# A change to a kernel

A Trainium2 kernel in raw Bass. Each change is traced through the code before it is run; then its result is given, and at the end why.

## The inputs

From the reference program:

~~~python
D_MODEL = 1024
BATCH = 1
SEQ = 256
DEPTH = 1
HEAD_DIM = 64
RWKV_HEADS = 12
RWKV_WIDTH = RWKV_HEADS * HEAD_DIM
DECAY_LORA = 64
ICLR_LORA = 64
GATE_LORA = 128
ATTN_GROUPS = ((128, 1), (512, 4), (2048, 16))
HEADS_PER_GROUP = 4
ATTN_HEADS = HEADS_PER_GROUP * len(ATTN_GROUPS)
ATTN_WIDTH = ATTN_HEADS * HEAD_DIM
ATTN_OUT_WIDTH = HEADS_PER_GROUP * HEAD_DIM
ATTN_BLOCK = 128
ROPE_THETA = 10000.0
D_FF = -(-8 * D_MODEL // (3 * 256)) * 256
SHIFT_WIDTH = 3 * RWKV_WIDTH + DECAY_LORA + ICLR_LORA + GATE_LORA
IN_WIDTH = SHIFT_WIDTH + 3 * ATTN_WIDTH + 2 * D_MODEL
NORM_EPS = 1e-6
GN_EPS = 64e-5
DEPTH_2 = 2
N_META = 16
BLOCK = 128
N_PAD = BLOCK - N_META
FOX_HEADS = 8
FOX_HEAD_DIM = D_MODEL // 16
FOX_WIDTH = FOX_HEADS * FOX_HEAD_DIM
GLA_HEADS = 4
GLA_WIDTH = D_MODEL // 2
GLA_DV = GLA_WIDTH // GLA_HEADS
GLA_DK = GLA_DV // 2
GLA_KWIDTH = GLA_HEADS * GLA_DK
GLA_GATE_RANK = 16
GLA_GATE_TEMP = 16.0
D_FF_2 = ((8 * D_MODEL // 3 + 127) // 128) * 128
def setup_inputs(seed=0):
    out = dict(first_inputs(seed))
    for name, value in second_inputs(seed + 1).items():
        if name != "x":
            out[name + "_2"] = value
    return out
def setup_inputs(seed=0):
    import zlib
    import numpy as np
    out = dict(_drawn_inputs(seed))
    spreads = {}
    factors = {'w2': 8.0,
     'lnx_b': 4.845,
     'g_gla_out_2': 11.777,
     'g_post_ffn1_2': 3.055,
     'g_pre_ffn2_2': 4.045,
     'g_post_ffn2_2': 5.836,
     'b_f_2': 46.968,
     'g_post_mix_2': 3.161}
    for name, (base, spread) in spreads.items():
        noise = np.random.default_rng([zlib.crc32(name.encode()), seed]).standard_normal(out[name].shape)
        drawn = base * np.exp(spread * noise) if base else spread * noise
        out[name] = __import__('jax').numpy.asarray(drawn.astype(out[name].dtype))
    for name, factor in factors.items():
        out[name] = (out[name] * factor).astype(out[name].dtype)
    return out
~~~

## The kernel

This version passes the check below. Parts that the changes do not touch are left out, as marked.

~~~python
from contextlib import ExitStack
import numpy as np
import concourse.bass as bass
from concourse import mybir
F32 = mybir.dt.float32
F32R = mybir.dt.float32r
ALU = mybir.AluOpType
ACT = mybir.ActivationFunctionType
AX = mybir.AxisListType.X
P = 128
D = 1024
KT = D // P
SEQ = 256
META = 16
TOK = META + SEQ
HD = 64
EPS = 1e-6
# ... lines 18 to 30 left out
GLA_C = 68
GLA_N = TOK // GLA_C
# ... lines 33 to 64 left out
    at, cols = {}, 0
# ... lines 66 to 68 left out
        at[name] = (cols, n)
# ... lines 70 to 73 left out
        at[name] = (cols, n)
# ... lines 75 to 86 left out
def constants():
    c = np.zeros((P, CONST_COLS), np.float32)
    def put(name, a):
        at, n = CONST[name]
# ... lines 91 to 103 left out
    for g, (window, dil) in enumerate(GROUPS):
        before, diag = q + P - k, q - k
# ... lines 106 to 121 left out
    g = np.arange(GLA_C)
# ... lines 123 to 125 left out
class Panel:
# ... lines 127 to 131 left out
    def ahead2(self):
        return Panel(self.half + 1, self.par)
# ... lines 134 to 148 left out
def allocate(k, nc, ctx):
    where = [16512]
    def at(name, shape, dt=F32, offset=None):
# ... lines 152 to 160 left out
    def chain(start, *items):
        out = []
        for name, shape, *dt in items:
            t, start = at(name, shape, dt[0] if dt else F32, offset=start)
            out.append(t)
        return out, start
# ... lines 167 to 173 left out
    k.root = fixed("root", [P, TOK])
    k.rstd = fixed("rstd", [P, TOK])
    norm_at = where[0]
    k.sq = fixed("sq", [P, 2, TOK])
# ... lines 178 to 185 left out
    k.eps = fixed("eps", [P, 2])
    k.warm = fixed("warm", [P, 8])
# ... lines 188 to 194 left out
    (k.a_hi, k.a_lo, k.sig, k.t_ff, k.a_ff, k.g_ff), end = chain(
# ... lines 196 to 199 left out
    (k.w3_hi, k.w3_lo), end = chain(third_at, ("w3_hi", [P, IN_K * P], F32R), ("w3_lo", [P, IN_K * P], F32R))
    assert end <= top
    k.scale = k.ssum
    (k.p_in, k.gates, k.c1), qkv_at = chain(
        arena, ("p_in", [P, SHIFT_TILES, SEQ + 1]), ("gates", [P, 16, SEQ]), ("c1", [P, RT, SEQ]))
    (k.qkv,), late = chain(qkv_at, ("qkv", [P, 18, SEQ]))
    ada_at = top - 4 * ADA_PRELOADED * ADA_K * P
    (k.ada_first,), end = chain(ada_at, ("ada_first", [P, ADA_PRELOADED, ADA_K * P]))
    k.ada_slot = k.ada_first[:, ADA_FIRST, :]
    assert h_end - 4 * KT * TOK <= ada_at and late <= ada_at + 4 * ADA_FIRST * ADA_K * P
    (k.qs, k.kz), end = chain(h_at, ("qs", [P, 3, SEQ]), ("kz", [P, 3, 2, SEQ]),)
    (k.vs, k.vz, k.s_att), end = chain(
        end, ("vs", [P, 3, SEQ]), ("vz", [P, 3, 2, 2, P]), ("s_att", [P, 2, 3, SEQ]))
    (k.rt1, k.rt2), _ = chain(norm_at, ("rt1", [P, 2, SEQ]), ("rt2", [P, 2, SEQ]))
    assert end <= h_end, (end, h_end)
    (k.p_att, k.pt_att, k.st_att), att_end = chain(
        late, ("p_att", [P, 2, 3, SEQ]), ("pt_att", [P, 2, 6, P]), ("st_att", [P, 2, 4]))
    assert att_end <= late + 4 * 2 * RT * SEQ + 96
    (k.bon, k.gate, k.tmp), end = chain(
        qkv_at, ("bon", [P, RT, SEQ]), ("gate", [P, RT, SEQ]), ("tmp", [P, RT, SEQ]))
    assert end <= late
    (k.beta, k.kap), rest = chain(late, ("beta", [P, RT, SEQ]), ("kap", [P, RT, SEQ]))
    (k.sw, k.kk, k.reset, k.w2p, k.a2p), end2 = chain(
        h_at, ("sw", [P, RT, SEQ]), ("kk", [P, RT, SEQ]), ("reset", [P, SEQ]), ("w2p", [P, RW]), ("a2p", [P, RW]))
    (k.g2,), end2 = chain(end2, ("g2", [P, RW]))
    assert end2 <= h_end
    (k.pc, k.yb_keep), rest = chain(rest, ("pc", [P, RT, NCH]), ("yb_keep", [P, 2, SEQ]))
# ... lines 227 to 232 left out
    for name, shape in names:
        (made[name],), place = chain(place, (name, shape))
    assert place <= h_end, (place, h_end)
    h_place = place
    place = rest
    for name, shape in (("qbt", st), ("qkt", st), ("au", bd), ("bet_bd", bd), ("bet_st", st), ("kat_bd", bd),
                        ("vt_bd", bd)):
        (made[name],), place = chain(place, (name, shape))
    assert place <= top, (place, top)
    place = qkv_at + 2 * 4 * RT * SEQ
    for name, shape in (("w_bd", bd), ("u_bd", bd), ("f_st", st), ("n_st", st)):
        (made[name],), place = chain(place, (name, shape))
    assert place <= late, (place, late)
    place = norm_at
    for name, shape in (("vt_st", st), ("u_st", st), ("m_bd", bd), ("s_st", [P, CHUNK]), ("s_bd", [P, 3, P])):
        (made[name],), place = chain(place, (name, shape))
# ... lines 249 to 251 left out
    for name, t in made.items():
        (second[name],), place = chain(place, (name + "_2nd", list(t.shape)))
    assert place <= 16512 + 4 * 6 * FT * P, place
    k.m = (made, second)
    (k.sel, k.per_head), end = chain(norm_end - 4 * (RT * 32 + SEQ), ("sel", [P, RT * 32]), ("per_head", [32, SEQ]))
    (k.spread,), _ = chain(h_end - 4 * RT * P, ("spread", [32, RT * P]))
    assert end2 <= h_end - 4 * RT * P and h_place <= h_end - 4 * RT * P
    (k.y1_hi, k.y1_lo), end = chain(arena, ("y1_hi", [P, KT, SEQ], F32R), ("y1_lo", [P, KT, SEQ], F32R))
    assert end <= arena + 4 * SHIFT_TILES * (SEQ + 1)
    (k.p2, k.y_hi, k.y_lo), mix_at = chain(
        arena, ("p2", [P, 40, TOK]), ("y_hi", [P, KT, TOK], F32R), ("y_lo", [P, KT, TOK], F32R))
    (k.small, k.wal, k.gcum), end = chain(mix_at, ("small", [P, TOK]), ("wal", [P, 256]), ("gcum", [P, 2, TOK]))
    (k.gst, k.cum, k.lf), end = chain(end, ("gst", [P, 2, 3, GLA_N]), ("cum", [P, TOK]), ("lf", [P, TOK]))
    (k.e1, k.e2, k.gr_), rest = chain(end, ("e1", [P, 2, TOK]), ("e2", [P, 2, TOK]), ("gr_", [P, 4, TOK]))
    (k.fvz, k.fpt, k.fstat, k.fy), rest = chain(
        rest, ("fvz", [P, 2, 3, 2, P]), ("fpt", [P, 2, 3, P]), ("fstat", [P, 2, 4]), ("fy", [P, TOK]))
    assert rest <= top, (rest, top)
    f_at = h_end - 4 * KT * TOK
    (k.fkz, k.fs, k.fp), rest = chain(
        f_at, ("fkz", [P, 2, 2, TOK]), ("fs", [P, 2, TOK]), ("fp", [P, 2, TOK]))
    assert rest <= h_end, (rest, h_end)
    (k.sel8, k.chl), rest = chain(norm_at, ("sel8", [CUM_ROWS, 8, P], F32R), ("chl", [CUM_ROWS, TOK], F32R))
    assert rest <= norm_end
    def spare(i):
        return 16512 + 4 * (i * FT * P + IN_K * P)
    spare_size = 4 * (FT - IN_K) * P
    k.g = ({}, {})
    place_f, place_norm, place_e = f_at, norm_at, end
    for s in range(2):
        g = k.g[s]
        (g["vt"],), place_f = chain(place_f, (f"gla_vt{s}", [GLA_C, GLA_N, 2, P]))
# ... lines 283 to 293 stand in the diff
    k.mb = ctx.enter_context(nc.psum_tensor("mb", [P, 4, 512], F32))
    k.stat = k.mb[:, 3, 0:TOK]
def semaphores(k, sem):
    k.landed = (sem("landed0"), sem("landed1"))
    k.ada_first_landed = [sem(f"ada_first_landed{i}") for i in range(ADA_PRELOADED)]
    k.ada_landed = [sem(f"ada_landed{i}") for i in range(ADA_MORE)]
# ... lines 300 to 313 left out
    k.sq_ready = sem("sq_ready")
# ... lines 315 to 318 left out
    k.root_ready = sem("root_ready")
# ... lines 320 to 394 left out
    k.gz_ready = sem("gz_ready")
    k.gexp_ready = sem("gexp_ready")
    k.gla_copy = sem("gla_copy")
    k.gla_tok = sem("gla_tok")
    k.gla_tok_evac = sem("gla_tok_evac")
# ... lines 400 to 406 stand in the diff
    k.gla_root = sem("gla_root")
    k.wh_y = sem("wh_y")
    k.gyh_ready = sem("gyh_ready")
    k.y_ready = sem("y_ready")
    k.settled = sem("settled")
# ... lines 412 to 425 left out
    k.meta_zero = sem("meta_zero")
# ... lines 427 to 442 left out
def const(k, name, rows=slice(0, P)):
    at, n = CONST[name]
    return k.const[rows, at:at + n]
def vec(k, name, t=0, layer=None, n=1, rows=slice(0, P)):
    at = VEC[name][0]
# ... lines 448 to 475 left out
    W = slice(META, TOK)
# ... lines 477 to 505 left out
def split_hi(k, act, p, size):
    for par in (0, 1):
        if par == p.par:
            act.wait_ge(k.landed[par], p.landed())
    act.wait_ge(k.panel_done, p.count(1))
    k.nc.scalar.activation(k.w_hi[:, p.par, 0:size * P], k.land[:, p.par, 0:size * P],
                           ACT.Copy).then_inc(k.hi_ready, 1)
# ... lines 513 to 516 left out
def split_hi_third(k, act, p, size):
    act.wait_ge(k.landed[p.par], p.landed())
    k.nc.scalar.activation(k.w3_hi[:, 0:size * P], k.land[:, p.par, 0:size * P], ACT.Copy).then_inc(k.hi_ready, 1)
# ... lines 520 to 523 left out
def ahead(fn, k, eng, p, nxt, size):
    if nxt is not None:
        fn(k, eng, p.ahead2(), size if nxt == "same" else nxt)
# ... lines 527 to 541 left out
def pe_project_z(k, pe, b, start, count, tiles, W, loop=0):
    n = W.stop - W.start
    done = 0
    def square_sum():
        nonlocal done
        pe.wait_ge(k.sq_ready, z_squares(b) + done + 1)
        moving = k.sq[:, 0, W] if done == 0 else k.f[:, done - 1, W]
        r = k.nc.tensor.matmul(k.mb[:, 2, 0:n], k.mean_ones[:, :], moving, start=done == 0, stop=done == KT)
        done += 1
# ... lines 551 to 556 stand in the diff
            last = tile_mm(k, k.acc[:, 2 * p.par + o, 0:n], p.par, o * KT + t, k.h_hi[:, t, W], k.h_lo[:, t, W],
                           t == 0, t == KT - 1)
        if t == KT - 1:
            last.then_inc(k.panel_done, 1)
        if t >= SUMS_BEHIND:
            square_sum()
    while done < KT:
        square_sum()
    square_sum().then_inc(k.z_sums, 1)
# ... lines 566 to 573 left out
def pe_project(k, pe, start, count, tiles, W, loop=0, ready=None):
# ... lines 575 to 594 left out
def dve_ada(k, dve, slot, src, sums_done):
# ... lines 596 to 598 left out
    for t in range(KT):
# ... lines 600 to 603 left out
        else:
            k.nc.vector.scalar_tensor_tensor(out, w[:, t], c, out, ALU.mult, ALU.add)
        if t % 4 == 3:
            dve.drain()
    k.nc.vector.tensor_tensor(sums, sums, more, ALU.add)
    dve.drain()
    k.nc.vector.tensor_tensor(sums[:, 0], sums[:, 0], sums[:, 1], ALU.add).then_inc(k.ada_products, 1)
# ... lines 611 to 613 left out
        last = k.nc.tensor.matmul(k.mb[:, 2, bass.ds(n * 2 + o, 1)], k.sq_post[:, 2 * slot, o * P:(o + 1) * P],
                                  k.mean_ones[:, 0:1], start=True, stop=True)
# ... lines 616 to 624 left out
def dve_mod(k, dve, first, n):
    k.nc.vector.scalar_tensor_tensor(k.mod[:, first:first + n], k.mb[:, 2, first:first + n], float(D),
                                     vec(k, "b_ada", first, n=n), ALU.mult, ALU.add)
# ... lines 628 to 650 left out
def pe_down(k, pe, start, W, first, loop=0):
# ... lines 652 to 656 left out
        last = tile_mm(k, k.acc[:, 2 * p.par, 0:n], p.par, t, k.a_hi[:, t, W], k.a_lo[:, t, W],
                       t == 0, t == FT - 1)
# ... lines 659 to 666 left out
def pe_branches(k, pe, start, W, y_hi, y_lo, first, loop=0, ready=None):
# ... lines 668 to 691 left out
def act_root(k, W):
    k.nc.scalar.activation(k.root[:, W], k.mb[:, 3, 0:W.stop - W.start], ACT.Sqrt,
                           bias=k.eps[:, 0:1]).then_inc(k.root_ready, 1)
def dve_rstd(k, dve, n, W):
    dve.wait_ge(k.root_ready, n + 1)
    k.nc.vector.reciprocal(k.rstd[:, W], k.root[:, W])
    dve.drain()
def act_pre_sums(k, act, i, W, updates=None):
    for t in range(KT):
# ... lines 701 to 703 left out
        k.nc.scalar.activation(k.sq[:, t % 2, W], k.x[:, t, W], ACT.Square).then_inc(k.sq_ready, 1)
    act.wait_ge(k.sq_used, i * KT + (KT + 2))
    act_root(k, W)
def act_pre(k, act, i, W, shift=None, updates=None):
    act_pre_sums(k, act, i, W, updates)
    act_pre_split(k, act, i, W, shift)
def act_pre_split(k, act, i, W, shift=None):
    for t in range(KT):
        act.wait_ge(k.n_ready, i * KT + (t + 1))
        if shift is None:
            r = k.nc.scalar.activation(k.h_hi[:, t, W], k.f[:, t, W], ACT.Copy)
# ... lines 715 to 717 left out
def dve_pre(k, dve, i, W, gain, shift=None):
    dve_rstd(k, dve, i * 2, W)
    dve_pre_apply(k, dve, i, W, gain, shift)
def dve_pre_apply(k, dve, i, W, gain, shift=None):
# ... lines 722 to 726 left out
    for t in range(KT):
# ... lines 728 to 735 left out
        else:
            r = v.scalar_tensor_tensor(k.h_lo[:, t, W], k.f[:, t, W], shift(t), hh, ALU.add, ALU.subtract)
        r.then_inc(k.hl_ready, 1)
def pe_pre(k, pe, i, W):
    for t in range(KT):
        pe.wait_ge(k.sq_ready, i * KT + (t + 1))
        k.nc.tensor.matmul(k.mb[:, 3, 0:W.stop - W.start], k.mean_ones[:, :], k.sq[:, t % 2, W],
                           start=t == 0, stop=t == KT - 1).then_inc(k.sq_used, 1)
def act_products(k, act, i, start, tiles, W, size, nxt, loop=0):
    n = W.stop - W.start
    def one(t, p, ahead_size):
        act.wait_ge(k.panel_done, p.count(3))
        for o in range(tiles):
            k.nc.scalar.activation(k.sq_post[:, 2 * p.par + o, W], k.acc[:, 2 * p.par + o, 0:n],
                                   ACT.Square).then_inc(k.sq_post_ready, 1)
        ahead(split_hi, k, act, p, ahead_size, size)
    section(act, start, KT // tiles, one, loop, nxt)
def dve_products(k, dve, i, start, tiles, W, size, nxt, loop=0):
    n = W.stop - W.start
    v = k.nc.vector
    def one(idx, p, ahead_size):
        dve.wait_ge(k.panel_done, p.count(3))
        for o in range(tiles):
# ... lines 759 to 762 left out
            r = v.tensor_tensor(k.ssum[:, W], k.ssum[:, W], k.sq_post[:, 2 * p.par + o, W], ALU.add)
# ... lines 764 to 768 left out
def dve_post(k, dve, i, W, gain, late=None, loop=0):
# ... lines 770 to 772 left out
    for t in range(0, KT, 2):
# ... lines 774 to 776 left out
        for u in (t, t + 1):
            v.tensor_tensor(k.x[:, u, W], k.x[:, u, W], k.f[:, u, W], ALU.add).then_inc(k.x_ready, 1)
# ... lines 779 to 784 left out
def pe_stat_z(k, pe, b, start, tiles, W, loop=0):
    stat = k.mb[:, 3, 0:W.stop - W.start]
    last = Panel.of(start + KT // tiles - 1, loop)
# ... lines 788 to 794 left out
def act_products_z(k, act, b, start, tiles, W, size, nxt, loop=0):
    n = W.stop - W.start
    count = KT // tiles
    def one(t, p, ahead_size):
        act.wait_ge(k.panel_done, p.count(3))
# ... lines 800 to 811 stand in the diff
    count = KT // tiles
    v = k.nc.vector
    v.memset(k.ssum[:, :], 0.0)
    dve.drain()
    def one(idx, p, ahead_size):
        dve.wait_ge(k.panel_done, p.count(3))
        for o in range(tiles):
# ... lines 819 to 823 left out
            if idx < count - 1:
                v.tensor_tensor(k.ssum[:, W], k.ssum[:, W], k.sq_post[:, 2 * p.par + o, W], ALU.add)
            dve.drain()
        if ahead_size == "same":
            split_lo(k, dve, p.ahead2(), size)
        elif ahead_size == "next":
            v.drain().then_inc(k.sums_ready, 1)
# ... lines 831 to 848 stand in the diff
    act.wait_ge(k.z_sums, b)
    a(k.scale[:, W], k.mb[:, 2, 0:W.stop - W.start], ACT.Sqrt).then_inc(k.scale_root, 1)
def dve_z(k, dve, b, W, gain, start, size, loop=0):
    v = k.nc.vector
    def u(g):
        s = slice(*g)
        v.tensor_tensor(k.x[:, s, W], k.x[:, s, W], over(k.root[:, W], g[1] - g[0]), ALU.mult)
    def z(g):
        s = slice(*g)
        v.tensor_tensor(k.x[:, s, W], k.x[:, s, W], k.f[:, s, W], ALU.add).then_inc(k.z_ready, g[1] - g[0])
    def rest(t):
        dve.wait_ge(k.hh_ready, (b + 1) * KT + (t + 1))
        v.scalar_tensor_tensor(k.h_lo[:, t, W], k.x[:, t, W], gain(t), k.h_hi[:, t, W].bitcast(F32), ALU.mult,
                               ALU.subtract).then_inc(k.hl_ready, 1)
    dve.wait_ge(k.root_ready, b + 3)
    if b == 1:
        dve.wait_ge(k.meta_zero, 1)
    u(Z_GROUPS[0])
    dve.drain()
    z(Z_GROUPS[0])
# ... lines 869 to 889 stand in the diff
    dve.wait_ge(k.scale_root, b)
    k.nc.vector.reciprocal(k.scale[:, W], k.scale[:, W])
    dve.drain()
def dve_undo_root(k, W, half):
    n = (W.stop - W.start) // 2
    c = slice(W.start + half * n, W.start + (half + 1) * n)
    k.nc.vector.reciprocal(k.rstd[:, c], k.root[:, c])
def dve_undo(k, W, t):
    k.nc.vector.tensor_tensor(k.x[:, t, W], k.x[:, t, W], k.rstd[:, W], ALU.mult)
def act_gate_up_z(k, act, i, start, W, nxt, loop=0):
    z = i - 1
    a = k.nc.scalar.activation
    def rounded(t):
        act.wait_ge(k.a_ready, z * FT + (t + 1))
        a(k.a_hi[:, t, W], k.a_ff[:, t % 2, W], ACT.Copy).then_inc(k.ah_ready, 1)
    def sigmoid(t):
        act.wait_ge(k.t1_ready, z * FT + (t + 1))
        a(k.sig[:, t % 2, W], k.t_ff[:, t % 2, W], ACT.Sigmoid).then_inc(k.sig_ready, 1)
    for t in range(GU):
# ... lines 909 to 917 stand in the diff
        sigmoid(t)
        if t > 0:
            rounded(t - 1)
def dve_gate_up_z(k, dve, b, i, start, W, nxt, loop=0):
    n = W.stop - W.start
    v = k.nc.vector
    c = k.scale[:, W]
    z = i - 1
    def scaled(t, p):
        dve.wait_ge(k.panel_done, p.count(3))
        v.tensor_tensor(k.t_ff[:, t % 2, W], k.acc[:, 2 * p.par, 0:n], c, ALU.mult).then_inc(k.t1_ready, 1)
        v.tensor_tensor(k.g_ff[:, t % 2, W], k.acc[:, 2 * p.par + 1, 0:n], c, ALU.mult).then_inc(k.acc_free, 1)
# ... lines 930 to 935 left out
    def rest(t):
        dve.wait_ge(k.ah_ready, i * FT + (t + 1))
        v.tensor_tensor(k.a_lo[:, t, W], k.a_ff[:, t % 2, W], k.a_hi[:, t, W].bitcast(F32),
                        ALU.subtract).then_inc(k.al_ready, 1)
    for t in range(GU):
        p = Panel.of(start + t, loop)
        scaled(t, p)
        if t > 0:
            product(t - 1)
        if t == GU - 1:
            dve.drain()
            rest(t - 2)
            dve.drain()
            product(t)
            rest(t - 1)
            split_lo(k, dve, p.ahead2(), nxt)
            rest(t)
            continue
        if t > 0:
            split_lo(k, dve, p.ahead2(), GU_K if t < GU - 2 else nxt)
        if t > 1:
            rest(t - 2)
# ... lines 958 to 962 left out
def act_gate_up(k, act, i, start, W, nxt, loop=0):
    n = W.stop - W.start
    def one(t, p, ahead_size):
        act.wait_ge(k.panel_done, p.count(3))
        k.nc.scalar.activation(k.sig[:, p.par, W], k.acc[:, 2 * p.par, 0:n], ACT.Sigmoid).then_inc(k.sig_ready, 1)
        ahead(split_hi, k, act, p, ahead_size, GU_K)
        act.wait_ge(k.acc_free, p.count(3))
        k.nc.scalar.activation(k.a_hi[:, bass.ds(t, 1), W].rearrange("p a n -> p (a n)"), k.a_ff[:, p.par, W],
                               ACT.Copy).then_inc(k.ah_ready, 1)
    section(act, start, GU, one, loop, nxt)
def dve_gate_up(k, dve, i, start, W, nxt, loop=0):
# ... lines 974 to 989 left out
def act_ffn(k, act, i, gu, down, post, W, nxt, loop=0):
# ... lines 991 to 999 left out
def dve_ffn(k, dve, i, gu, down, post, W, gain, nxt, loop=0):
# ... lines 1001 to 1012 left out
def pe_ffn(k, pe, i, pre, gu, down, W, nxt, loop=0):
    if i == 0:
        pe_pre(k, pe, pre, W)
        pe_project(k, pe, gu, GU, 2, W, loop, ready=(k.hl_ready, pre * KT))
# ... lines 1017 to 1023 left out
def act_ahead_only(k, act, start, count, size, nxt, loop=0):
    section(act, start, count, lambda t, p, s: ahead(split_hi, k, act, p, s, size), loop, nxt, unrolled=True)
def act_copy_out(k, act, start, count, tiles, dst, n, size, nxt, loop=0, signal=None):
    def one(i, p, ahead_size):
        ahead(split_hi, k, act, p, ahead_size, size)
        act.wait_ge(k.panel_done, p.count(3))
        k.nc.scalar.activation(dst(i), k.acc[:, 2 * p.par:2 * p.par + tiles, 0:n], ACT.Copy).then_inc(k.acc_free, 1)
# ... lines 1031 to 1033 left out
def dve_copy_out(k, dve, start, count, tiles, dst, n, size, nxt, loop=0):
    def one(i, p, ahead_size):
        dve.wait_ge(k.panel_done, p.count(3))
        k.nc.vector.tensor_tensor(dst(i), k.acc[:, 2 * p.par:2 * p.par + tiles, 0:n], over(k.scale[:, 0:n], tiles),
# ... lines 1038 to 1040 left out
    section(dve, start, count, one, loop, nxt, unrolled=True)
def dve_merge(k, dve, i, start, n, ga, gb, W, nxt, loop=0):
    v = k.nc.vector
    def one(t, p, ahead_size):
# ... lines 1045 to 1048 left out
        v.tensor_tensor(k.sq_post[:, p.par, 0:n], k.upd[:, 0, 0:n], k.upd[:, 1, 0:n],
                        ALU.add).then_inc(k.merged, 1)
# ... lines 1051 to 1058 left out
def act_merge(k, act, i, start, n, W, nxt, loop=0):
    def one(t, p, ahead_size):
        ahead(split_hi, k, act, p, ahead_size, AB_K)
        act.wait_ge(k.merged, i * KT + (t + 1))
        k.nc.scalar.activation(k.h_hi[:, bass.ds(t, 1), W].rearrange("p a n -> p (a n)"),
                               k.sq_post[:, p.par, 0:n], ACT.Copy).then_inc(k.yh_ready, 1)
# ... lines 1065 to 1069 left out
HALVES = (slice(0, HD), slice(HD, P))
def att_transposed(k, h, i, n):
    if i < 4:
        bank, at = (k.mb[:, 0, :], k.acc[:, 3, :])[h], i * P
    else:
        bank, at = k.mb[:, 3, :], (2 * h + i - 4) * P
    return bank[:, at:at + n * P]
def pool_att(k, pool):
    k.nc.gpsimd.memset(k.kz[:, :, :, :], 0.0)
    k.nc.gpsimd.memset(k.vz[:, :, :, :, :], 0.0).then_inc(k.gates_ready, 1)
    rwkv_zero(k, k.nc.gpsimd, 1, ZEROED_LATE + ZEROED_EARLY)
def pe_att(k, pe):
    nc = k.nc
    ident = const(k, "ident")
    with pe.Fori(0, 2) as hp:
# ... lines 1085 to 1100 left out
        def scores(qb):
            n = (qb + 1) * P
            for h in range(2):
                pe.wait_ge(k.masked, hp * 4 + (2 * qb + h + 1))
                for g in range(3):
                    last = nc.tensor.matmul((k.mb, k.acc)[h][:, 1 + g // 2, (g % 2) * SEQ:(g % 2) * SEQ + n],
                                            k.qs[:, g, qb * P:(qb + 1) * P], k.kz[:, g, h, 0:n],
# ... lines 1108 to 1129 left out
def act_att(k, act):
    nc = k.nc
    with act.Fori(0, 2) as hp:
        act.wait_ge(k.pv_evac, hp + 1)
        for g in range(3):
            last = nc.scalar.activation(k.vs[:, g, :], tile(k.qkv, hp + (12 + 2 * g)), ACT.Copy)
# ... lines 1136 to 1138 left out
        for h in range(2):
            src = k.mb[:, 3, :].rearrange("p (g b c) -> p (g b) c", g=2, b=2)[:, :, HALVES[h]]
            last = nc.scalar.activation(k.vz[:, 0:2, :, h, HALVES[h]].rearrange("p g b c -> p (g b) c"), src, ACT.Copy)
        last.then_inc(k.v_evac, 1)
        act.wait_ge(k.v_tok, hp * 2 + 2)
        for h in range(2):
            src = k.mb[:, 0, 0:2 * P].rearrange("p (b c) -> p b c", b=2)[:, :, HALVES[h]]
            last = nc.scalar.activation(k.vz[:, 2, :, h, HALVES[h]], src, ACT.Copy)
# ... lines 1147 to 1166 left out
def dve_att(k, dve):
# ... lines 1168 to 1170 left out
    with dve.Fori(0, 2) as hp:
# ... lines 1172 to 1185 left out
        for qb in range(2):
            n = (qb + 1) * P
            cols = slice((1 - qb) * P, 2 * P)
            for h in range(2):
# ... lines 1190 to 1194 left out
                v.scalar_tensor_tensor(k.s_att[:, h, 2, 0:n], bank[:, 2, 0:n], HD ** -0.5, mask[:, 2, cols],
                                       ALU.mult, ALU.add).then_inc(k.masked, 1)
# ... lines 1197 to 1234 left out
        last = k.nc.tensor.matmul(k.mb[:, b, :], const(k, "pair_ones"), s[:, b * 512:(b + 1) * 512],
                                  start=True, stop=True)
# ... lines 1237 to 1240 left out
        last = k.nc.tensor.matmul(k.acc[0:32, 3, 0:SEQ], k.sel[:, c * 32:(c + 1) * 32], src[:, c, :],
                                  start=c == 0, stop=c == RT - 1)
# ... lines 1243 to 1246 left out
        last = k.nc.tensor.matmul(k.acc[:, c // 2, (c % 2) * SEQ:(c % 2 + 1) * SEQ],
                                  k.spread[:, c * P:(c + 1) * P], k.per_head[:, :], start=True, stop=True)
# ... lines 1249 to 1267 left out
def act_rwkv_prep(k, act):
# ... lines 1269 to 1271 left out
        last = a(k.tmp[:, t, :], k.p_in[:, T_K + t, x], ACT.Square, scale=vec(k, "k_k", t))
# ... lines 1273 to 1277 left out
    a(k.per_head[:, :], k.acc[0:32, 3, 0:SEQ], ACT.Sqrt).then_inc(k.kk_root, 1)
    a(k.p_in[:, T_G, x], k.p_in[:, T_G, x], ACT.Sigmoid).then_inc(k.wg_ready, 1)
    for c in range(RT):
# ... lines 1281 to 1284 left out
        a(k.gate[:, c, :], k.mb[:, b + 1, 0:SEQ], ACT.Copy).then_inc(k.lora_evac, 1)
    act.wait_ge(k.c_ready, 1)
    a(k.bon[:, :, :], k.c1[:, :, :], ACT.Exp, scale=DECAY).then_inc(k.exp_ready, 1)
    a(k.tmp[:, :, :], k.c1[:, :, :], ACT.Exp, scale=-DECAY).then_inc(k.exp_ready, 1)
    a(k.sw[:, :, :], k.sw[:, :, :], ACT.Exp, scale=-DECAY).then_inc(k.exp_ready, 1)
# ... lines 1290 to 1319 left out
        last = v.scalar_tensor_tensor(k.c1[:, t, :], k.p_in[:, T_R + t, x], vec(k, "r_k", t), k.kap[:, t, :],
                                      ALU.mult, ALU.mult)
# ... lines 1322 to 1334 left out
STREAMS = (0, 1)
def nth(j, per, idx, s):
    return j * (2 * per) + (2 * idx + s + 1)
# ... lines 1338 to 1342 left out
        last = engine.memset(k.m[s][name][:, :, :], 0.0)
# ... lines 1344 to 1446 left out
def act_rwkv_pairs(k, act):
# ... lines 1448 to 1453 left out
        for h, rows in enumerate(HALVES):
            r = a(k.m[s][name][rows, :, HALVES[h]], src[rows, :, 0:half], ACT.Copy)
        return r
    def st(dst, src, scale=1.0):
        for h, rows in enumerate(HALVES):
# ... lines 1459 to 1461 left out
    with act.Fori(0, RT // 2) as j:
# ... lines 1463 to 1491 left out
        for s in STREAMS:
            pair = j * 2 + s
            act.wait_ge(k.mfn_mm, nth(j, 1, 0, s))
            for c in range(NCH - 1):
                last = a(k.m[s]["n_st"][:, c, :], banks[s][:, 2, c * half:(c + 1) * half], ACT.Copy,
                         scale=k.pc[:, bass.ds(pair, 1), c:c + 1].rearrange("p a n -> p (a n)"))
            last.then_inc(k.mfn_evac, 1)
def dve_rwkv_pairs(k, dve):
# ... lines 1500 to 1507 left out
        for h, rows in enumerate(HALVES):
# ... lines 1509 to 1513 left out
    with dve.Fori(0, RT // 2) as j:
# ... lines 1515 to 1564 left out
        for s in STREAMS:
# ... lines 1566 to 1570 left out
            tt(m["f_st"][:, :, :], blocks(s, 1, half), chunks(tile(k.p_in, pair + T_R, slice(1, SEQ + 1))),
               ALU.add).then_inc(k.chain_evac, 1)
        def state(s, c, src):
# ... lines 1574 to 1579 left out
        for c in (1, 2):
# ... lines 1581 to 1587 left out
            for s in STREAMS:
                state(s, c, k.m[s]["s_st"][:, :]).then_inc(k.chain_evac, 1)
# ... lines 1590 to 1596 left out
def act_rwkv_out(k, act):
# ... lines 1598 to 1601 left out
    a(k.per_head[:, :], k.acc[0:32, 3, 0:SEQ], ACT.Sqrt, bias=k.eps[0:32, 1:2],
      scale=1.0 / HD).then_inc(k.gn_root, 1)
    act.wait_ge(k.gn_norm, 1)
    for t in range(RT):
        last = a(k.c1[:, t, :], k.c1[:, t, :], ACT.Identity, bias=vec(k, "lnx_b", t), scale=vec(k, "lnx_w", t))
# ... lines 1607 to 1609 left out
    a(k.y1_hi[:, RT:KT, :], k.yb_keep[:, :, :], ACT.Copy).then_inc(k.gn_root, 1)
# ... lines 1611 to 1656 left out
    p, W = mixed_panel(l, r), chunk_columns(l, c)
# ... lines 1658 to 1664 left out
        last = tile_mm(k, k.acc[:, 2 + o, 0:W.stop - W.start], p.par, o * KT + t, k.h_hi[:, t, W], k.h_lo[:, t, W],
                       t == 0, t == KT - 1)
# ... lines 1667 to 1681 left out
def dve_chunk_evac(k, dve, l, c):
    r, o = divmod(c, 2)
    p, W = mixed_panel(l, r), chunk_columns(l, c)
    if o == 0:
        dve.wait_ge(k.chunk_done, l * MIXED + r + 1)
    else:
        dve.wait_ge(k.panel_done, p.count(3))
    k.nc.vector.tensor_tensor(chunk_tile(k, l, c), k.acc[:, 2 + o, 0:W.stop - W.start], k.scale[:, W],
                              ALU.mult).then_inc((k.chunk_free, k.acc_free)[o], 1)
def dve_chunk_split(k, dve, l, c):
    if c % 2 == 0 and c > 0:
        r = c // 2 + 1
        split_lo(k, dve, mixed_panel(l, r), IN_K if r < MIXED else AB_K)
# ... lines 1695 to 1699 left out
        last = k.nc.tensor.matmul(k.mb[:, t, 0:TOK], k.wal[:, t * P:(t + 1) * P], k.small[:, :], start=True, stop=True)
    last.then_inc(k.dec_mm, 1)
def act_in_early(k, act, l, start, loop):
    a = k.nc.scalar.activation
    def one(i, p, ahead_size):
        ahead(split_hi, k, act, p, ahead_size, IN_K)
# ... lines 1706 to 1711 left out
        elif i == 2:
            a(k.lf[0:8, :], k.lf[0:8, :], ACT.Exp, scale=-1.0)
            a(k.e1[:, :, :], k.e1[:, :, :], ACT.Exp, scale=-1.0)
# ... lines 1715 to 1718 left out
def act_gla_decay(k, act, l):
# ... lines 1720 to 1722 left out
    a(k.e1[:, :, :], k.e2[:, :, :], ACT.Exp, scale=s)
    a(k.gst[:, :, :, :], k.gst[:, :, :, :], ACT.Exp, scale=s)
    act.drain()
    a(k.e2[:, :, :], k.e2[:, :, :], ACT.Exp, scale=-s).then_inc(k.gexp_ready, 1)
def dve_in_early(k, dve, l, start, loop):
    v = k.nc.vector
    def one(i, p, ahead_size):
        dve.wait_ge(k.panel_done, p.count(3))
        v.tensor_tensor(k.p2[:, 2 + 2 * i:4 + 2 * i, :], k.acc[:, 2 * p.par:2 * p.par + 2, 0:TOK],
                        over(k.scale[:, :], 2), ALU.mult).then_inc(k.acc_free, 1)
# ... lines 1733 to 1740 left out
        if i == 2:
            v.tensor_scalar(k.cum[0:8, :], k.small[FF_ROWS, :], vec(k, "b_f", layer=l, rows=FF_ROWS), 0.0, ALU.add,
                            ALU.min)
            dve.wait_ge(k.dec_abs, l + 1)
            for t in range(2):
                v.tensor_scalar(k.gcum[:, t, :], k.mb[:, t, 0:TOK], vec(k, "b_alpha", t, l), 0.0, ALU.add, ALU.min)
            v.memset(k.e2[:, :, :], 1.0)
            dve.drain()
        elif i == 3:
# ... lines 1750 to 1753 left out
            v.tensor_tensor_scan(k.cum[0:8, :], k.e2[0:8, 0, :], k.lf[0:8, :], 0.0, ALU.mult, ALU.add)
# ... lines 1755 to 1757 left out
            v.memset(k.e2[:, :, 0:TOK:GLA_C], 0.0)
# ... lines 1759 to 1761 left out
        elif i == 4:
            for t in range(2):
                v.tensor_tensor_scan(k.gcum[:, t, :], k.e2[:, t, :], k.e1[:, t, :], 0.0, ALU.mult, ALU.add)
            dve.drain()
            for t in range(2):
                g = k.gcum[:, t, :].rearrange("p (n c) -> p n c", n=GLA_N)
                mid = g[:, :, GLA_C // 2:GLA_C // 2 + 1]
                v.tensor_tensor(k.e2[:, t, :].rearrange("p (n c) -> p n c", n=GLA_N), g,
                                mid.broadcast_to([P, GLA_N, GLA_C]), ALU.subtract)
                v.tensor_copy(k.gst[:, t, 0, :], mid.rearrange("p n c -> p (n c)"))
                v.tensor_copy(k.gst[:, t, 1, :], g[:, :, GLA_C - 1:GLA_C].rearrange("p n c -> p (n c)"))
                v.tensor_tensor(k.gst[:, t, 2, :], g[:, :, GLA_C - 1:GLA_C].rearrange("p n c -> p (n c)"),
# ... lines 1774 to 1785 left out
def pool_mixer(k, pool, d, l):
# ... lines 1787 to 1796 left out
    for s in STREAMS:
        g.memset(k.g[s]["kz"][:, :, :], 0.0)
        g.memset(k.g[s]["scaled"][:, :, :, :], 0.0)
    pool.drain()
    eye = const(k, "eye8", slice(0, 8)).unsqueeze(2).broadcast_to([8, 8, P])
    for rows in (CUM_HI, CUM_LO):
        g.tensor_scalar(k.sel8[rows, :, :], eye, -float(HD) ** 0.5, None, ALU.mult)
        pool.drain()
    def keys(i):
        for h, rows in enumerate(HALVES):
# ... lines 1807 to 1815 left out
    for s in STREAMS:
        for h, rows in enumerate(HALVES):
            last = g.tensor_copy(k.g[s]["kz"][rows, h, :], k.p2[rows, T_GK + s, :])
        last.then_inc(k.gla_copy, 1)
def gla_chunk(n):
    return slice(n * GLA_C, (n + 1) * GLA_C)
def gla_banks(k, stage, s):
    six = (k.mb[:, 0], k.mb[:, 1], k.mb[:, 2], k.mb[:, 3], k.acc[:, 0], k.acc[:, 1])
    places = {"tok": ((2, 0, 1), (4, 5, 3)), "att": ((2, 0), (1, 4)), "state": ((3, 5), (2, 0)),
              "o": ((0, 1), (2, 3)), "mean": ((4, 5), (0, 1))}
    return [six[i] for i in places[stage][s]]
def pe_mixer(k, pe, l):
# ... lines 1828 to 1832 left out
    def token_major(i):
        for b, (lo, hi) in enumerate(BLOCKS):
# ... lines 1835 to 1895 left out
    at = n_steps + 2
    pe.wait_ge(k.gqk_ready, l + 1)
    pe.wait_ge(k.t_ready, l * FOX_PAIRS + (FOX_PAIRS + 1))
    for s in STREAMS:
        key, *value = gla_banks(k, "tok", s)
        for n in range(GLA_N):
            nc.tensor.transpose(key[0:GLA_C, n * P:(n + 1) * P], k.p2[:, T_GK + s, gla_chunk(n)], ident)
            for h in range(2):
                last = nc.tensor.transpose(value[h][0:GLA_C, n * P:(n + 1) * P],
# ... lines 1905 to 1907 left out
    for s in STREAMS:
# ... lines 1909 to 1911 left out
        for h in range(2):
            for n in range(GLA_N):
                c = gla_chunk(n)
                last = mm(gla_banks(k, "att", s)[h][0:GLA_C, c], k.g[s]["kz"][:, h, c], k.p2[:, T_GQ + s, c],
# ... lines 1916 to 1918 left out
    for s in STREAMS:
        if s == 1:
            pe.wait_ge(k.gla_att_evac, nth(l, 1, 0, 0))
        for h in range(2):
            for n in range(GLA_N - 1):
                last = mm(gla_banks(k, "state", s)[h][:, n * P:(n + 1) * P], k.g[s]["kt"][:, n, :],
                          k.g[s]["vt"][:, n, h, :], start=True, stop=True)
        last.then_inc(k.gla_state, 1)
        pe_chunk(k, pe, l, at + 3 + s)
    pe_chunk(k, pe, l, at + 5)
# ... lines 1929 to 1935 stand in the diff
                out = gla_banks(k, "o", s)[h][:, c]
                last = mm(out, k.g[s]["vt"][:, n, h, :], k.g[s]["at"][:, n, h, :], start=True, stop=n == 0)
                if n > 0:
                    last = mm(out, k.g[s]["scaled"][:, n - 1, h, :], k.p2[:, T_GQ + s, c], start=False, stop=True)
        last.then_inc(k.gla_o, 1)
    pe_chunk(k, pe, l, at + 7)
    for s in STREAMS:
# ... lines 1943 to 1945 left out
        for h in range(2):
            last = mm(gla_banks(k, "mean", s)[h][:, 0:TOK], k.mean_ones[:, :], k.g[s]["sq"][:, h, :], start=True,
# ... lines 1948 to 1951 left out
def act_mixer(k, act, l):
# ... lines 1953 to 1955 left out
    W = mixed_columns(l)
    def values(i):
        act.wait_ge(k.fox_tok, l * FOX_PAIRS + (i + 1))
        src = k.mb[:, 3, 0:3 * P].rearrange("p (c n) -> p c n", c=3)
        for h in range(2):
            a(k.fvz[0:META, i % 2, 0, h, HALVES[h]], src[0:META, 0, HALVES[h]], ACT.Copy)
            last = a(k.fvz[:, i % 2, 1:3, h, HALVES[h]], src[:, 1:3, HALVES[h]], ACT.Copy)
# ... lines 1963 to 1973 left out
    def turned(q):
# ... lines 1975 to 1977 left out
        for h in range(2):
# ... lines 1979 to 1982 left out
            last = a(k.fpt[0:META, h, 0, 0:n], tr[0:META, 0, 0:n], ACT.Copy)
            if b > 0:
                last = a(k.fpt[:, h, 1:b + 1, 0:n], tr[:, 1:b + 1, 0:n], ACT.Copy)
            last.then_inc(k.fox_pt, 1)
    def output(i):
        act.wait_ge(k.t_ready, l * FOX_PAIRS + (i + 2))
        a(k.y_hi[:, i, W], k.fy[:, W], ACT.Copy).then_inc(k.y_ready, 1)
# ... lines 1990 to 2006 left out
    at = n_steps + 1
    act_chunk_evac(k, act, l, at)
    act.wait_ge(k.gla_tok, nth(l, 1, 0, 0))
    for dst, src in zip((k.g[0]["kt"][:, :, :], k.g[0]["vt"][:, :, 0, :], k.g[0]["vt"][:, :, 1, :]),
                        gla_banks(k, "tok", 0)):
        a(dst, src[0:GLA_C].rearrange("p (n c) -> p n c", n=GLA_N), ACT.Copy).then_inc(k.gla_tok_evac, 1)
    act_chunk_split(k, act, l, at)
    act_chunk_evac(k, act, l, at + 1)
    act.wait_ge(k.gla_tok, nth(l, 1, 0, 1))
# ... lines 2016 to 2023 stand in the diff
        if c == at + 5:
# ... lines 2025 to 2030 stand in the diff
        for h in range(2):
            last = a(k.g[s]["sq"][:, h, :], gla_banks(k, "o", s)[h][:, 0:TOK], ACT.Square)
        last.then_inc(k.gla_sq, 1)
    act_chunk_split(k, act, l, at + 7)
    act_chunk_evac(k, act, l, at + 8)
    for s in STREAMS:
        act.wait_ge(k.gla_mean, nth(l, 1, 0, s))
        for h in range(2):
            last = a(k.g[s]["sq"][:, h, :], gla_banks(k, "mean", s)[h][:, 0:TOK], ACT.Sqrt, bias=k.eps[:, 0:1],
                     scale=float(D) / P)
        last.then_inc(k.gla_root, 1)
    act_chunk_split(k, act, l, at + 8)
    for c in range(at + 9, CHUNKS):
        act_chunk_evac(k, act, l, c)
        if c in (at + 10, at + 11):
            s = c - (at + 10)
            act.wait_ge(k.wh_y, nth(l, 1, 0, s))
            a(k.y_hi[:, 4 + 2 * s:6 + 2 * s, :], k.g[s]["o"][:, :, :], ACT.Copy).then_inc(k.gyh_ready, 1)
        act_chunk_split(k, act, l, c)
    act_chunk_gate(k, act, l, CHUNKS - 1).then_inc(k.mix_gates, 1)
def dve_mixer(k, dve, l):
    v = k.nc.vector
    mask = const(k, "mask_fox")
    gm = const(k, "gla_mask", slice(0, GLA_C))
    steps, first = fox_steps(l)
    n_steps = len(steps)
    W = mixed_columns(l)
    def masked(q):
# ... lines 2059 to 2061 left out
        at = (TOK - P) - lo
        for h in range(2):
            dve.wait_ge(k.fox_sc, fox_nth(l, q, h))
            v.scalar_tensor_tensor(k.fs[0:n, h, 0:hi], k.mb[0:n, h, 0:hi], HD ** -0.5, mask[0:n, at:at + hi],
                                   ALU.mult, ALU.add).then_inc(k.fox_masked, 1)
# ... lines 2067 to 2087 left out
    for q in range(n_steps + 1):
        dve_chunk_evac(k, dve, l, q)
# ... lines 2090 to 2097 left out
        dve_chunk_split(k, dve, l, q)
    dve_gla_scale(k, dve, l)
    at = n_steps + 1
    dve_chunk_evac(k, dve, l, at)
    output_lo(FOX_PAIRS - 1)
    dve_chunk_split(k, dve, l, at)
    dve_chunk_evac(k, dve, l, at + 1)
    dve.wait_ge(k.gla_tok, nth(l, 1, 0, 1))
    for h in range(2):
        v.tensor_copy(k.g[1]["vt"][:, :, h, :], gla_banks(k, "tok", 1)[1 + h][0:GLA_C].rearrange(
            "p (n c) -> p n c", n=GLA_N)).then_inc(k.gla_value_evac, 1)
    dve_chunk_split(k, dve, l, at + 1)
    dve_chunk_evac(k, dve, l, at + 2)
    for s in STREAMS:
        dve.wait_ge(k.gla_att, nth(l, 1, 0, s))
        for h in range(2):
            last = v.tensor_tensor(k.g[s]["at"][:, :, h, :],
                                   gla_banks(k, "att", s)[h][0:GLA_C, 0:TOK].rearrange("p (n c) -> p n c", n=GLA_N),
                                   over(gm, GLA_N), ALU.mult)
        last.then_inc(k.gla_att_evac, 1)
    dve_chunk_split(k, dve, l, at + 2)
    dve_chunk_evac(k, dve, l, at + 3)
    dve_chunk_split(k, dve, l, at + 3)
# ... lines 2121 to 2152 stand in the diff
        for h in range(2):
            last = v.tensor_copy(k.g[s]["o"][:, h, :], gla_banks(k, "o", s)[h][:, 0:TOK])
        last.then_inc(k.gla_copied, 1)
    dve_chunk_split(k, dve, l, at + 7)
    for c in range(at + 8, at + 10):
        s = c - (at + 8)
        dve_chunk_evac(k, dve, l, c)
        dve_chunk_split(k, dve, l, c)
        sq, o = k.g[s]["sq"], k.g[s]["o"]
        dve.wait_ge(k.gla_root, nth(l, 1, 0, s))
        v.reciprocal(sq[:, :, :], sq[:, :, :])
        dve.drain()
        for h in range(2):
            v.scalar_tensor_tensor(o[:, h, :], o[:, h, :], vec(k, "g_gla", 2 * s + h, l), sq[:, h, :], ALU.mult,
# ... lines 2167 to 2169 left out
    for c in range(at + 10, CHUNKS):
        dve_chunk_evac(k, dve, l, c)
# ... lines 2172 to 2176 left out
        dve_chunk_split(k, dve, l, c)
    dve_chunk_split(k, dve, l, CHUNKS)
# ... lines 2179 to 2206 left out
        W = mixed_columns(l)
# ... lines 2208 to 2222 left out
def program_scalar(k, act, d):
# ... lines 2224 to 2229 left out
    prologue(split_hi, k, act, 0, IN_K)
# ... lines 2231 to 2253 left out
        W = mixed_columns(l)
# ... lines 2255 to 2268 left out
def program_vector(k, dve):
# ... lines 2270 to 2296 left out
    v.scalar_tensor_tensor(k.fold[:, 0, :], k.mod[:, 8:16], 1.0, vec(k, "g_pre_mix", n=KT), ALU.add, ALU.mult)
# ... lines 2298 to 2304 left out
    v.scalar_tensor_tensor(k.fold[:, 2, :], k.mod[:, 32:40], 1.0, vec(k, "g_pre_ffn", n=KT), ALU.add, ALU.mult)
# ... lines 2306 to 2320 left out
        W = mixed_columns(l)
# ... lines 2322 to 2339 left out
def program_gpsimd(k, pool, d):
    g = k.nc.gpsimd
    g.memset(k.mean_ones[:, :], 1.0 / D)
    g.memset(k.eps[:, 0:1], EPS)
    g.memset(k.eps[:, 1:2], GN_EPS).then_inc(k.const_ready, 1)
# ... lines 2345 to 2358 left out
    g.memset(k.root[:, 0:META], 1.0)
    g.memset(k.f[:, :, 0:META], 0.0)
    pool.drain().then_inc(k.meta_zero, 1)
# ... lines 2362 to 2385 left out
def panels(w, per):
    kt, nt = w.shape[0] // P, w.shape[1] // P
    return w.reshape(kt, P, nt // per, per, P).transpose(2, 1, 3, 0, 4).reshape(nt // per, P, per * kt * P)
# ... lines 2389 to 2392 left out
def lay_out(x):
# ... lines 2394 to 2399 left out
        at, n = VEC[name]
# ... lines 2401 to 2426 left out
    heads = (c[:, None] // HD == np.arange(32)[None, :]).astype(np.float32)
# ... lines 2428 to 2433 left out
        return np.concatenate([fn(l) for l in range(LAYERS)], 0)
# ... lines 2435 to 2438 left out
        fq, fk, fv, ff, gq, gk, gv, ga, gr, ma, mb = (w[:, e - s:e] for s, e in zip(sizes, ends))
# ... lines 2440 to 2461 left out
~~~

## The check

Each version is built for the chip and then run in the instruction-level simulator with its race detector on. The run must end, and the outputs must be finite and agree with the reference within bounds. A version can fail by a data race, a semaphore race, a deadlock, NaN or inf, wrong values, a read of memory that it has not written, or a refusal by the build. The simulator fills memory that was never written with NaN and refuses most reads of bytes that still belong to an earlier tile. The race detector takes semaphore waits and drains, with what follows from them, as order. Queue order serves between TensorE's matmuls and transposes, except in the row-tile case below; on another engine it does not order a compute instruction's write after an earlier compute instruction's read, whatever the distance. It also counts as data races, when nothing orders them, two engines on one PSUM bank and 32-partition quadrant, reads included; two matmuls from different row tiles of one tiling mode into one bank and quadrant; and two Pool instructions in which different Q7 cores both read or both write the same 16 partitions, the cores being counted from each operand's start partition. A wait on an engine's compute instruction covers its earlier compute instructions. Most reads of SBUF or PSUM bytes last written under another tensor's name are refused, padding included.

## Change 1, to the kernel above

~~~diff
--- before.py
+++ after.py
@@ -283,11 +283,12 @@
         (g["at"], g["o"]), place_norm = chain(
             place_norm, (f"gla_at{s}", [GLA_C, GLA_N, 2, GLA_C]), (f"gla_o{s}", [P, 2, TOK]))
         (g["sq"],), place_e = chain(place_e, (f"gla_sq{s}", [P, 2, TOK]))
-        (g["kz"], g["state"]), full = chain(spare(s), (f"gla_kz{s}", [P, 2, TOK]), (f"gla_state{s}", [P, P]))
+        (g["kz"], even), full = chain(spare(s), (f"gla_kz{s}", [P, 2, TOK]), (f"gla_state{s}", [P, P]))
         assert full <= spare(s) + spare_size
         (g["scaled"],), full = chain(spare(2 + s), (f"gla_scaled{s}", [P, 3, 2, P]))
         assert full <= spare(2 + s) + spare_size
-        (g["kt"],), full = chain(spare(4 + s), (f"gla_kt{s}", [GLA_C, GLA_N, P]))
+        (g["kt"], odd), full = chain(spare(4 + s), (f"gla_kt{s}", [GLA_C, GLA_N, P]), (f"gla_state_odd{s}", [P, P]))
+        g["state"] = (even, odd)
         assert full <= spare(4 + s) + spare_size
     assert place_f <= h_end and place_norm <= norm_end and place_e <= end + 4 * 4 * TOK
     k.acc = ctx.enter_context(nc.psum_tensor("acc", [P, 4, 512], F32))
@@ -400,7 +401,8 @@
     k.gla_att = sem("gla_att")
     k.gla_att_evac = sem("gla_att_evac")
     k.gla_state = sem("gla_state")
-    k.gla_state_evac = sem("gla_state_evac")
+    k.gla_update = sem("gla_update")
+    k.gla_scaled = sem("gla_scaled")
     k.gla_o = sem("gla_o")
     k.gla_sq = sem("gla_sq")
     k.gla_mean = sem("gla_mean")
@@ -551,6 +553,7 @@
         return r
     p = Panel.of(start, loop)
     panel_begin(k, pe, p)
+    square_sum()
     for t in range(KT):
         pe.wait_ge(k.hl_ready, (b + 1) * KT + (t + 1))
         for o in range(tiles):
@@ -800,12 +803,13 @@
         for o in range(tiles):
             k.nc.scalar.activation(k.sq_post[:, 2 * p.par + o, W], k.acc[:, 2 * p.par + o, 0:n],
                                    ACT.Square).then_inc(k.sq_post_ready, 1)
+        if t == 0:
+            k.nc.scalar.activation(k.warm[:, b:b + 1], k.eps[:, 0:1], ACT.Sqrt)
         if ahead_size == "same":
             split_hi(k, act, p.ahead2(), size)
         elif ahead_size == "next":
             split_hi(k, act, p.ahead2(), nxt)
             split_hi_third(k, act, Panel.of(start + count + 1, loop), nxt)
-            k.nc.scalar.activation(k.warm[:, b:b + 1], k.eps[:, 0:1], ACT.Sqrt)
     section(act, start, count, one, loop, ("next", None), unrolled=True)
 def dve_products_z(k, dve, b, start, tiles, W, size, gain, nxt, loop=0):
     n = W.stop - W.start
@@ -831,18 +835,20 @@
             split_lo(k, dve, p.ahead2(), nxt)
             split_lo_third(k, dve, Panel.of(start + count + 1, loop), nxt)
     section(dve, start, count, one, loop, ("next", None), unrolled=True)
-SUMS_BEHIND = 3
+SUMS_BEHIND = 2
 Z_GROUPS = ((0, 1), (1, 2), (2, 4), (4, 6), (6, 8))
 def act_z(k, act, b, post, W, gain, start, size, loop=0):
     a = k.nc.scalar.activation
     act.wait_ge(k.stat_done, b + 1)
     act_root(k, post)
+    if b == 1:
+        act.wait_ge(k.meta_zero, 1)
+    act.wait_ge(k.root_ready, b + 3)
+    a(k.sq[:, 0, W], k.root[:, W], ACT.Square, scale=float(np.sqrt(8 * EPS))).then_inc(k.sq_ready, 1)
     for t in range(KT):
         act.wait_ge(k.z_ready, (b - 1) * KT + (t + 1))
         a(k.h_hi[:, t, W], k.x[:, t, W], ACT.Copy, scale=gain(t)).then_inc(k.hh_ready, 1)
-        if t == 0:
-            a(k.sq[:, 0, W], k.root[:, W], ACT.Square, scale=float(np.sqrt(8 * EPS))).then_inc(k.sq_ready, 1)
-        else:
+        if t > 0:
             a(k.f[:, t - 1, W], k.x[:, t - 1, W], ACT.Square).then_inc(k.sq_ready, 1)
     a(k.f[:, KT - 1, W], k.x[:, KT - 1, W], ACT.Square).then_inc(k.sq_ready, 1)
     split_hi(k, act, Panel.of(start, loop).ahead2(), size)
@@ -869,21 +875,14 @@
     u(Z_GROUPS[1])
     dve.drain()
     z(Z_GROUPS[1])
-    u(Z_GROUPS[2])
     rest(0)
-    dve.drain()
-    z(Z_GROUPS[2])
-    rest(1)
-    u(Z_GROUPS[3])
-    rest(2)
-    dve.drain()
-    z(Z_GROUPS[3])
-    rest(3)
-    u(Z_GROUPS[4])
-    rest(4)
-    dve.drain()
-    z(Z_GROUPS[4])
-    for t in (5, 6, 7):
+    for g in (2, 3, 4):
+        u(Z_GROUPS[g])
+        for t in range(Z_GROUPS[g - 1][0], Z_GROUPS[g - 1][1]):
+            rest(t)
+        dve.drain()
+        z(Z_GROUPS[g])
+    for t in range(*Z_GROUPS[4]):
         rest(t)
     split_lo(k, dve, Panel.of(start, loop).ahead2(), size)
 def dve_scale(k, dve, b, W):
@@ -909,9 +908,9 @@
         p = Panel.of(start + t, loop)
         if t == GU - 1:
             sigmoid(t)
+            split_hi(k, act, p.ahead2(), nxt)
             rounded(t - 1)
             rounded(t)
-            split_hi(k, act, p.ahead2(), nxt)
             continue
         if t > 0:
             split_hi(k, act, p.ahead2(), GU_K if t < GU - 2 else nxt)
@@ -1929,7 +1928,7 @@
     pe_chunk(k, pe, l, at + 6)
     for s in STREAMS:
         pe.wait_ge(k.gla_att_evac, nth(l, 1, 0, s))
-        pe.wait_ge(k.gla_state_evac, l + 1)
+        pe.wait_ge(k.gla_scaled, nth(l, GLA_N - 1, GLA_N - 2, s))
         for h in range(2):
             for n in range(GLA_N):
                 c = gla_chunk(n)
@@ -2016,8 +2015,17 @@
     a(k.g[1]["kt"][:, :, :], gla_banks(k, "tok", 1)[0][0:GLA_C].rearrange("p (n c) -> p n c", n=GLA_N),
       ACT.Copy).then_inc(k.gla_tok_evac, 1)
     act_chunk_split(k, act, l, at + 1)
+    def scaled(n):
+        for s in STREAMS:
+            act.wait_ge(k.gla_update, nth(l, GLA_N - 1, n, s))
+            for h, rows in enumerate(HALVES):
+                last = a(k.g[s]["scaled"][rows, n, h, :], k.g[s]["state"][n % 2][rows, :], ACT.Copy,
+                         scale=k.gst[rows, s, 0, n + 1:n + 2])
+            last.then_inc(k.gla_scaled, 1)
     for c in range(at + 2, at + 7):
         act_chunk_evac(k, act, l, c)
+        if c == at + 6:
+            scaled(2)
         if c == at + 4:
             act.wait_ge(k.acc_free, mixed_panel(l, 5).count(3))
             a(k.gr_[:, :, :], k.p2[:, T_GR:T_GR + 4, :], ACT.Sigmoid).then_inc(k.gr_ready, 1)
@@ -2025,6 +2033,8 @@
             for raw in range(CHUNKS - GATE_CHUNKS, n_steps + 2):
                 act_chunk_gate(k, act, l, raw)
         act_chunk_split(k, act, l, c)
+        if c in (at + 4, at + 5):
+            scaled(c - (at + 4))
     act_chunk_evac(k, act, l, at + 7)
     for s in STREAMS:
         act.wait_ge(k.gla_o, nth(l, 1, 0, s))
@@ -2121,32 +2131,32 @@
     dve_chunk_evac(k, dve, l, at + 4)
     dve.wait_ge(k.gla_state, l * 2 + 2)
     heads = [(s, h, rows) for s in STREAMS for h, rows in enumerate(HALVES)]
-    for n in range(GLA_N - 1):
+    def states(n):
+        for s in STREAMS:
+            if n == 2:
+                dve.wait_ge(k.gla_scaled, nth(l, GLA_N - 1, 0, s))
+            if n > 0:
+                v.tensor_scalar(k.g[s]["state"][n % 2][:, :], k.g[s]["state"][1 - n % 2][:, :],
+                                k.gst[:, s, 1, n:n + 1], None, ALU.mult)
+        dve.drain()
         for s, h, rows in heads:
-            state = k.g[s]["state"][rows, :]
-            if n > 0:
-                v.tensor_scalar(state, state, k.gst[rows, s, 1, n:n + 1], None, ALU.mult)
-        if n > 0:
-            dve.drain()
-        for s, h, rows in heads:
-            state = k.g[s]["state"][rows, :]
+            state = k.g[s]["state"][n % 2][rows, :]
             add = gla_banks(k, "state", s)[h][rows, n * P:(n + 1) * P]
             if n > 0:
-                v.scalar_tensor_tensor(state, add, k.gst[rows, s, 2, n:n + 1], state, ALU.mult, ALU.add)
+                r = v.scalar_tensor_tensor(state, add, k.gst[rows, s, 2, n:n + 1], state, ALU.mult, ALU.add)
             else:
-                v.tensor_scalar(state, add, k.gst[rows, s, 2, n:n + 1], None, ALU.mult)
+                r = v.tensor_scalar(state, add, k.gst[rows, s, 2, n:n + 1], None, ALU.mult)
+            if h == 1:
+                r.then_inc(k.gla_update, 1)
         dve.drain()
-        for s, h, rows in heads:
-            last = v.tensor_scalar(k.g[s]["scaled"][rows, n, h, :], k.g[s]["state"][rows, :],
-                                   k.gst[rows, s, 0, n + 1:n + 2], None, ALU.mult)
-    last.then_inc(k.gla_state_evac, 1)
-    dve_chunk_split(k, dve, l, at + 4)
+    states(0)
+    dve_chunk_split(k, dve, l, at + 5)
+    states(1)
     dve_chunk_evac(k, dve, l, at + 5)
+    states(2)
+    dve_chunk_evac(k, dve, l, at + 6)
     dve.wait_ge(k.gr_ready, l + 1)
     v.tensor_tensor(k.gr_[:, :, :], k.gr_[:, :, :], k.p2[:, T_GR:T_GR + 4, :], ALU.mult)
-    dve_chunk_split(k, dve, l, at + 5)
-    dve_chunk_evac(k, dve, l, at + 6)
-    dve_chunk_split(k, dve, l, at + 6)
     dve_chunk_evac(k, dve, l, at + 7)
     for s in STREAMS:
         dve.wait_ge(k.gla_sq, nth(l, 1, 0, s))
~~~

### Trace

1. Hunks in diff order.
- allocate: `g["state"]` becomes the pair `(even, odd)`; `gla_state_odd{s}` [P, P] is added behind `gla_kt{s}`.
- semaphores: `gla_state_evac` goes; `gla_update` and `gla_scaled` come.
- pe_project_z: one `square_sum()` before the t loop (PSUM mb bank 2).
- act_products_z: the warm Sqrt moves to t == 0.
- `SUMS_BEHIND` 3 to 2; act_z: the `k.sq` square moves ahead of the z loop, with waits on `meta_zero` and `root_ready`.
- dve_z: the unrolled groups become a loop.
- act_gate_up_z: on the last trip `split_hi` precedes both `rounded` calls.
- pe_mixer: the "o" stage waits `gla_scaled` per stream.
- act_mixer: `scaled(n)` moves here from Vector, at chunks at+4, at+5, at+6.
- dve_mixer: `states(n)` with ping-pong state, and evacuations and splits reordered.

2. Space. GLA_C = 68 and GLA_N = 4. FT = D_FF/P = 2816/128 = 22. `gla_kt` takes 4·128·4 = 2048 B and the odd state 512 B, 2560 in all. `spare_size` is 4·(22 − IN_K)·128, which is 3072 B if IN_K is 16; `gla_kz` plus `gla_state` already passes with 2176 + 512 = 2688 B under the same bound. It fits.

3. pe_project_z count. First call: done 0, moving `k.sq`. Then t = 2..7 makes six calls (done 7), the while makes one (done 8), and the last has done == KT, with stop and `z_sums`. Nine matmuls, as `start=done == 0, stop=done == KT` demands. Each waits `z_squares(b) + done + 1`. ACT emits `sq` first, then f[0] to f[7], so the counting order is kept.

4. Can the early `k.sq` square read an unfinished root? `act_root` increments `root_ready`, and ACT now waits `root_ready >= b + 3`, the same count Vector uses. The META columns come from Pool, guarded by `meta_zero` at b == 1. Does PE waiting for the first square block anything ACT needs? That square depends only on `stat_done`, the root and, at b == 1, `meta_zero`, so no cycle forms.

5. dve_z by hand. After z(group 1) comes rest(0); g=2: u(2,4), rest(1), drain, z; g=3: u(4,6), rest(2), rest(3), drain, z; g=4: u(6,8), rest(4), rest(5), drain, z; then rest(6), rest(7). Each rest(t) waits `hh_ready` for a t whose z group is already out. All eight are covered in order.

6. act_gate_up_z, last trip. `split_hi` for the panel two ahead needs its landing and panel p done. Vector meanwhile may wait on `ah_ready` for `rest(t - 2)`, already issued in an earlier trip. `rounded(t - 1)` needs product(t − 1), which Vector issues before any wait on the new split. No cycle. The warm activation writes a scratch column only.

7. The removed `dve_chunk_split(at + 4)` and `(at + 6)`. The body acts only `if c % 2 == 0 and c > 0`. `fox_steps` is left out; an even n_steps makes `at = n_steps + 1` odd, so at+4 and at+6 are no-ops and at+5 is the real split. That the change keeps only at+5 fits this parity.

8. Deadlock over split(at + 5) before evac(at + 5)? `act_chunk_evac` is left out. Its catch-up `range(CHUNKS - GATE_CHUNKS, n_steps + 2)` and the trailing `act_chunk_gate(k, act, l, CHUNKS - 1)` fit a lag of one chunk, so it would need evac(at + 4), already done. ACT then does the hi split for Vector's split(at + 5), next scaled(0) after states(0), next scaled(1) after states(1). At at+6 it does scaled(2), which needs states(2); states(2) needs only scaled(0). The chain moves on.

9. Ping-pong state. states(0) writes buffer 0, half by half. states(1) scales buffer 0 into buffer 1, drains, adds, drains. states(2) overwrites buffer 0, which ACT read in scaled(0); it waits `gla_scaled >= nth(l, 3, 0, s)`, i.e. 1 and 2 for l = 0. The numbering nth = 6l + 2n + s + 1 matches the increments: one per stream per n. Closed.

10. The "o" stage and its PSUM banks. `gla_banks` gives state s=0 (mb3, acc1), state s=1 `(2, 0)`: h=0 in mb2, h=1 in mb0. Stage "o" s=0 is `(0, 1)`: mb0 and mb1. So the s=0 output overwrites the bank that holds s=1, h=1 state products. Does its wait cover the last read of that bank? The previous wait, `k.gla_state_evac, l + 1`, came after all heads. Now for l=0, s=0, PE waits `nth(0, 3, 2, 0)` = 5.

11. Who produces 5? ACT in `scaled(2)`, s=0, after `gla_update >= 5`. Vector makes `gla_update` 5 at n=2 on head (s=0, h=1), through `if h == 1: r.then_inc(k.gla_update, 1)`. Still to come on Vector are (s=1, h=0) reading mb2 and (s=1, h=1) reading `add = gla_banks(k, "state", 1)[1][rows, 2*P:3*P]`, which is mb0, partitions 64–127, columns 256–383. `gla_scaled` 5 does not include that read; only 6 does.

12. PE then issues `mm(out, k.g[0]["vt"][:, n, 0, :], ...)` into mb0, 128 output partitions, columns 0–271. Columns 256–271 overlap the read outright, and in any case bank and quadrants 2 and 3 are the same. The Trainium skill's PSUM page says engines must be kept apart by bank × quadrant, and that a TensorE write beside a VectorE read there raises a collision.

13. Could another PE wait cover it? `pe_chunk(k, pe, l, at + 6)` in PE numbering is chunk at+7 in Vector numbering, an o=0 chunk into acc bank 2. Its reuse needs evac(at+5), which Vector does before states(2). Its panel's lo split is split(at+5), before states(1). Only a wait on evac(at+6) would follow states(2), and that evacuation belongs to o=1, acc bank 3. The wait lines of `pe_chunk` are left out, so an extra wait cannot be excluded. `gla_att_evac` is earlier still. Nothing printed orders the two.

14. Stream s=1 of "o" (mb2, mb3) waits 6, which follows Vector's (s=1, h=1) update and with it all earlier reads. That side is sound.

15. Weighing: allocation, counts, ping-pong and queue order close. The per-stream wait in pe_mixer releases PE into mb0 two heads too early, against Vector's last state read there. The forecast is a data race on mb bank 0, with the unseen `pe_chunk` waits as the main doubt.

Verdict before the run: it fails with a data race (chance of passing: 19 in 100).

### Result

The version failed with a data race.

~~~text
PsumBankConflict: PSUM bank conflict (core 0): PE WRITE(mb) and the earlier DVE READ(mb) both use PSUM bank 4, partitions 64-95, and nothing orders them: the earlier instruction is DVE instruction #1277 and engine PE is only synchronized with DVE instructions through #1275.
Prior Instruction I-15872 : DVE TensorScalarPtr out=[dt.float32@gla_state1_199_set+8192:[[128, 64], [1, 128]]] in=[dt.float32@mb_set+131328:[[2048, 64], [1, 128]], dt.float32@gst_170_set+1558:[[24, 64], [1, 1]], dt.float32@gla_state1_199_set+8192:[[128, 64], [1, 128]]] op0=AluOpType.mult reverse0=False op1=AluOpType.add reverse1=False apply_transpose=False is_tensor_scalar_addr=False is_scalar_tensor_tensor=True is_tensor_tensor_scan=False negate_second_output=False  update:S[gla_update]++1
Current Instruction I-6317 :  PE Matmult wait:S[gla_scaled]>=5 out=[dt.float32@mb_set:[[2048, 128], [1, 68]]] in=[dt.float32@gla_at0_186_set:[[544, 68], [1, 68]], dt.float32@gla_vt0_185_set:[[1024, 68], [1, 128]]] start_tensor_calc=True stop_tensor_calc=True tile_size=(128, 128) tile_position=(0, 0) 
~~~

## Trying a fix

Steps 10 to 12 found it: PE's `gla_scaled` >= 5 reaches DVE #1275, while #1277 reads `mb_set+131328` (partition 64, column 256), bank 4 being mb0. Both streams must wait for stream 1's count, 6, which also covers its `att` read of mb1.

~~~diff
--- before.py
+++ after.py
@@ -1929,5 +1929,5 @@
     for s in STREAMS:
         pe.wait_ge(k.gla_att_evac, nth(l, 1, 0, s))
-        pe.wait_ge(k.gla_scaled, nth(l, GLA_N - 1, GLA_N - 2, s))
+        pe.wait_ge(k.gla_scaled, nth(l, GLA_N - 1, GLA_N - 2, 1))
         for h in range(2):
             for n in range(GLA_N):
~~~

Count 6 comes from `scaled(2)` on stream 1, which waits for `gla_update` 6, attached to DVE's last state read. That read and the earlier reads of mb0 and mb1 then precede the matmuls. Neither ACT nor DVE needs an "o" result to reach count 6, so no cycle appears. No count or space changes. The main risk is a second fault later in the reordered mixer or in layer 1, where left-out waits matter. Chance of passing: 82 in 100.

The patched version passed the check.

The run confirms that the check passes with this wait, but the patched version was not run on a chip. The fault is cured, with somewhat more order than needed: stream 0 now also waits for ACT's `scaled(2)` copies of stream 1, where `gla_update` 6, beside stream 0's own `gla_scaled` 5, would cover the read. The try's "must" is therefore too strong for stream 0. The forecast's claim that no cycle appears rests partly on left-out chunk helpers.

## Why change 1 failed

The deciding rule is the one from the Trainium skill's PSUM page: different engines are kept apart by bank × quadrant, whichever stream the data belongs to. In the starting kernel, `pe.wait_ge(k.gla_state_evac, l + 1)` followed the work on all heads and so protected the bank. On a chip, overlapping accesses would raise `PSUM_COLLISION` and could return wrong read data. An n = 3 matmul finished before the read would overwrite columns 256–271 of the product.

The trace in hindsight. Steps 10 to 12 decided it and hold. The failing run settles step 13's open doubt: no left-out `pe_chunk` wait orders PE after that read.

Step 2 took IN_K to be 16, step 7 the parity of `n_steps`, and step 8 the lag of `act_chunk_evac`; all rest on left-out lines. The patched version keeps that code unchanged and passes, so the check finds no fault there, though the pass does not prove each assumption. Step 14's claim for stream 1 is consistent with the patched version, which uses its count for both streams.

To carry over. When one wait after all streams is split into a wait per stream, list the PSUM banks and quadrants each stream uses next and check whether another engine's last reads or writes for another stream use them; the waits must cover those accesses as well as the stream's own data.
